# A change to a kernel

A Trainium2 kernel in Tile. Each change is traced through the code before it is run; then its result is given, and at the end why.

## The inputs

From the reference program:

~~~python
D_MODEL = 1024
BATCH = 1
SEQ = 2048
DEPTH = 2
CHUNK = 64
N_META = 16
EPS = 1e-6
N_EVEN = (DEPTH + 1) // 2
N_ODD = DEPTH // 2
CONV_W = 4
LRU_WIDTH = D_MODEL
LRU_BLOCKS = 4
LRU_BLOCK = LRU_WIDTH // LRU_BLOCKS
RG_LRU_C = 8.0
SSD_WIDTH = D_MODEL
SSD_HEAD_DIM = 64
SSD_HEADS = SSD_WIDTH // SSD_HEAD_DIM
SSD_GROUPS = 2
SSD_HPG = SSD_HEADS // SSD_GROUPS
SSD_STATE = 128
SSD_CHUNK = CHUNK
SSD_CONV_DIM = SSD_WIDTH + 2 * SSD_GROUPS * SSD_STATE
EVEN_SPLITS = (LRU_WIDTH, 2 * LRU_WIDTH, 2 * LRU_WIDTH + SSD_WIDTH,
               2 * LRU_WIDTH + SSD_WIDTH + SSD_CONV_DIM)
EVEN_IN = 2 * LRU_WIDTH + SSD_WIDTH + SSD_CONV_DIM + SSD_HEADS
EVEN_MIX = LRU_WIDTH + SSD_WIDTH
SB_HEADS = 16
SB_HEAD_DIM = D_MODEL // SB_HEADS
SB_WIDTH = SB_HEADS * SB_HEAD_DIM
SB_BLOCK = 128
ODD_IN = 4 * SB_WIDTH
kernel_name = 'hybrid_rglru_ssd_stickbreaking_meta'
~~~

The reference program's inputs, by name, type and shape:

~~~text
x: float32 [1, 2048, 1024]
meta: float32 [16, 1024]
even_norm: float32 [1, 1024]
even_w_in: float32 [1, 1024, 4624]
lru_conv_w: float32 [1, 4, 1024]
lru_conv_b: float32 [1, 1024]
lru_w_a: float32 [1, 4, 256, 256]
lru_b_a: float32 [1, 1024]
lru_w_x: float32 [1, 4, 256, 256]
lru_b_x: float32 [1, 1024]
lru_lambda: float32 [1, 1024]
ssd_conv_w: float32 [1, 4, 1536]
ssd_conv_b: float32 [1, 1536]
ssd_dt_bias: float32 [1, 16]
ssd_a_log: float32 [1, 16]
ssd_d: float32 [1, 16]
ssd_norm: float32 [1, 1024]
even_w_out: float32 [1, 2048, 1024]
odd_norm: float32 [1, 1024]
odd_w_in: float32 [1, 1024, 4096]
odd_w_out: float32 [1, 1024, 1024]
final_norm: float32 [1024]
~~~

## The kernel

This version passes the check below. Parts that the changes do not touch are left out, as marked.

~~~python
from contextlib import ExitStack
import concourse.bass as bass
import concourse.tile as tile
from concourse import mybir
from concourse.masks import make_identity
from concourse._compat import with_exitstack
F32 = mybir.dt.float32
F32R = mybir.dt.float32r
F16 = mybir.dt.float16
I32 = mybir.dt.int32
AF = mybir.ActivationFunctionType
ALU = mybir.AluOpType
# ... lines 13 to 15 left out
P = 128
D = 1024
KT = 8
NM = 16
SEQ = 2048
L = NM + SEQ
EPS = 1e-6
HEADS = 16
EXP_MASK = 0x7F800000
POOLW = (1, 3, 5, 7)
VGROUPS = ([0], [1, 2, 3, 4], [5, 6, 7, 8], [9, 10, 11, 12], [13, 14, 15, 16])
PROJ_OFF = 70.0
PROJ_STRETCH = 1.6
# ... lines 29 to 34 stand in the diff
D_MM = 0.0
D_TWO = 4
TILES = [(0, NM)] + [(NM + P * i, P) for i in range(SEQ // P)]
NT = len(TILES)
CHUNKS = [(0, 412), (412, 412), (824, 412), (1236, 412), (1648, 416)]
CW = 416
# ... lines 41 to 44 left out
class Op:
    __slots__ = ("eng", "dur", "fn", "prio", "lat", "deps", "succ", "nd", "allocs", "bufs", "fin", "ready", "seq", "rank")
class Planner:
# ... lines 48 to 51 left out
    def buf(self, tag, form=None):
        return Buf(tag, form)
    def op(self, eng, dur, fn, r=(), w=(), deps=(), prio=0.0, lat=0.0, rank=None):
        o = Op()
        o.eng, o.dur, o.fn, o.prio, o.lat = eng, dur, fn, prio, lat
        o.rank = prio if rank is None else rank
        o.succ, o.allocs, o.bufs, o.fin, o.ready, o.seq = [], [], [], None, 0.0, len(self.ops)
        ds = set(deps)
        for lst, wr in ((r, False), (w, True)):
            for b in lst:
                b, key = b if isinstance(b, tuple) else (b, None)
                if b not in o.bufs:
                    o.bufs.append(b)
                    b.users.append(o)
                    if b.first is None:
                        b.first = o
                        if b.tag is not None:
                            o.allocs.append(b)
                    else:
                        ds.add(b.first)
                st = b.state.setdefault(key, [None, []])
                if wr:
                    if st[0] is not None:
                        ds.add(st[0])
                    ds.update(st[1])
                    st[0], st[1] = o, []
                else:
                    if st[0] is not None:
                        ds.add(st[0])
                    st[1].append(o)
        ds.discard(o)
        o.deps = ds
        o.nd = len(ds)
        for x in ds:
            x.succ.append(o)
        self.ops.append(o)
        return o
    def run(self):
# ... lines 90 to 101 left out
        for o in self.ops:
            for b in o.allocs:
                if b.tag in self.fixed:
                    plan.setdefault(b.tag, []).append((o.rank, o.seq, b))
# ... lines 106 to 121 left out
        done = 0
        while done < len(self.ops):
            best = None
            for e in engs:
                c = clk[e]
                pick = None
# ... lines 128 to 134 stand in the diff
                if pick is not None and (best is None or pick[0][0] < best[0][0]):
                    best = pick
            assert best is not None, "no op can start"
            (t, _, _), o = best
            e = o.eng
            avail[e].remove(o)
            o.fin = t + o.dur + o.lat
# ... lines 142 to 150 left out
            for x in o.succ:
                x.nd -= 1
                d = 0.0 if x.eng == e and not o.lat else (self.MARGIN if x.eng == "T" else self.XLAT)
# ... lines 154 to 158 left out
def trunk_kernel(ctx: ExitStack, tc: tile.TileContext, a: dict, out: bass.AP, stop=None):
    nc = tc.nc
    V, S, G, T = nc.vector, nc.scalar, nc.gpsimd, nc.tensor
    def pool(name, bufs=1, side="left", space=None, stack=None):
        kw = dict(name=name, bufs=bufs, reuse_waits="tile")
# ... lines 164 to 177 left out
    ya_d = dram.tile([2, P, KT, L], F16, name="ya_d")
# ... lines 179 to 182 left out
    o_d = dram.tile([P, KT, SEQ], F32, name="o_d")
# ... lines 184 to 188 left out
    G.affine_select(out=tri, in_=ones, pattern=[[1, P]], compare_op=ALU.is_ge,
                    fill=0.0, base=0, channel_multiplier=-1)
    nhalf = const.tile([P, 1], F32, name="nhalf")
    V.memset(nhalf, -0.5)
    uh = slab.tile([P, KT, L], F16, name="uh")
    ul = slab.tile([P, KT, L], F16, name="ul")
    def rows(t):
        t0, n = TILES[t]
        return meta if t == 0 else x[0, t0 - NM:t0 - NM + n, :]
    def pow2_floor(dst, src):
        V.tensor_scalar(out=dst, in0=src, scalar1=1e-30, scalar2=None, op0=ALU.max)
        V.tensor_scalar(out=dst.bitcast(I32), in0=dst.bitcast(I32), scalar1=EXP_MASK,
                        scalar2=None, op0=ALU.bitwise_and)
    def rstd_of(ss, n, width, k=1.0):
        r = small.tile([P, 1], F32, name="rstd")
        V.tensor_scalar(out=r[:n], in0=ss[:n], scalar1=1.0 / (width * k * k),
                        scalar2=EPS / (k * k), op0=ALU.mult, op1=ALU.add)
        G.tensor_tensor(out=r[:n], in0=r[:n], in1=nhalf[:n], op=ALU.pow)
        return r
    def scaled_gain(p, src, name):
        row = p.tile([P, D], F32, name=name)
        nc.sync.dma_start(out=row, in_=src.rearrange("(o n) -> o n", o=1).to_broadcast([P, D]))
        m = small.tile([P, 1], F32, name="gm")
        V.tensor_reduce(out=m, in_=row, op=ALU.max, axis=AX.X, apply_absolute_value=True)
# ... lines 213 to 215 left out
        V.reciprocal(out=r, in_=p2)
        V.tensor_scalar(out=row, in0=row, scalar1=r, scalar2=512.0, op0=ALU.mult, op1=ALU.mult)
        inv = const.tile([P, 1], F32, name=name + "_inv")
        V.tensor_scalar(out=inv, in0=p2, scalar1=1.0 / 512.0, scalar2=None, op0=ALU.mult)
        return row, inv
    class WPrep:
# ... lines 222 to 224 left out
        def load(self, i):
# ... lines 226 to 229 left out
            raw = self.wp.tile([P, KT, self.width], F32, name="wraw", bufs=2)
            nc.sync.dma_start(out=raw[:, :, :n], in_=src.rearrange("(k p) c -> p k c", p=P))
            self.raws[i] = raw, n
        def scale(self, i):
            if i >= len(self.groups):
                return
            raw, n = self.raws[i]
            m = small.tile([P, 1], F32, name="wm")
            V.tensor_reduce(out=m, in_=raw[:, :, :n], op=ALU.max, axis=AX.XY, apply_absolute_value=True)
            ps = self.ps.tile([P, 1], F32, name="wps", tag="misc")
            T.matmul(ps, ones, m, start=True, stop=True)
# ... lines 241 to 249 left out
        def split(self, i):
            if i >= len(self.groups):
                return
            raw, n = self.raws.pop(i)
            s, c = self.ready[i]
            hi = self.wp.tile([P, KT, self.width], F16, name="whi", bufs=2)
            lo = self.wp.tile([P, KT, self.width], F16, name="wlo", bufs=2)
            S.activation(out=hi[:, :, :n], in_=raw[:, :, :n], func=AF.Copy, scale=s)
            V.scalar_tensor_tensor(out=lo[:, :, :n], in0=raw[:, :, :n], scalar=s, in1=hi[:, :, :n],
# ... lines 259 to 262 left out
    def mm3(ps, lhs, rhs, nk, start=True, stop=True):
        lh, ll = lhs
        rh, rl = rhs
        for k in range(nk):
            T.matmul(ps, lh(k), rh(k), start=start and k == 0, stop=False)
            T.matmul(ps, lh(k), rl(k), start=False, stop=False)
            T.matmul(ps, ll(k), rh(k), start=False, stop=stop and k == nk - 1)
# ... lines 270 to 273 left out
        V.scalar_tensor_tensor(out=e, in0=xin, scalar=-1.0, in1=xin, op0=ALU.mult, op1=ALU.max)
        S.activation(out=e, in_=e, func=AF.Exp, scale=-1.0)
        V.tensor_scalar(out=q, in0=e, scalar1=2.0, scalar2=None, op0=ALU.add)
        V.reciprocal(out=q, in_=q)
        V.tensor_tensor(out=e, in0=e, in1=q, op=ALU.mult)
        V.tensor_tensor(out=s2, in0=e, in1=e, op=ALU.mult)
        V.tensor_scalar(out=q, in0=s2, scalar1=1.0 / 17, scalar2=None, op0=ALU.mult)
        for d in (15, 13, 11, 9, 7, 5, 3):
            V.scalar_tensor_tensor(out=q, in0=q, scalar=1.0 / d, in1=s2, op0=ALU.add, op1=ALU.mult)
        V.scalar_tensor_tensor(out=q, in0=q, scalar=1.0, in1=e, op0=ALU.add, op1=ALU.mult)
        V.tensor_scalar(out=e, in0=xin, scalar1=0.0, scalar2=None, op0=ALU.max)
        V.scalar_tensor_tensor(out=dst, in0=q, scalar=2.0, in1=e, op0=ALU.mult, op1=ALU.add)
# ... lines 286 to 294 left out
        S.activation(out=hi[:, k0:k0 + 4, c0:c0 + n], in_=tr[:, :, :n], func=AF.Copy)
        V.tensor_tensor(out=lo[:, k0:k0 + 4, c0:c0 + n], in0=tr[:, :, :n],
                        in1=hi[:, k0:k0 + 4, c0:c0 + n], op=ALU.subtract)
    def normalise(src, n, grow, junk):
        ss = small.tile([P, 1], F32, name="ss")
        S.activation(out=junk[:n], in_=src[:n], func=AF.Square, accum_out=ss[:n])
        r = rstd_of(ss, n, D)
        V.scalar_tensor_tensor(out=src[:n], in0=src[:n], scalar=r[:n], in1=grow[:n],
                               op0=ALU.mult, op1=ALU.mult)
# ... lines 304 to 315 left out
    with ExitStack() as s0:
# ... lines 317 to 336 left out
        pr = p01.tile([9, D], F32, name="pr")
# ... lines 338 to 347 left out
        V.tensor_copy(out=prm, in_=tp)
# ... lines 349 to 351 left out
        V.tensor_copy(out=scv, in_=tq)
        nl = p01.tile([P, KT], F32, name="nl")
        V.tensor_scalar(out=nl, in0=prm[:, :, 7], scalar1=-1.0, scalar2=None, op0=ALU.mult)
        softplus(p01, nl, psp, "a")
        V.tensor_scalar(out=nsp, in0=psp, scalar1=-8.0, scalar2=None, op0=ALU.mult)
        V.tensor_scalar(out=psp, in0=psp, scalar1=8.0, scalar2=None, op0=ALU.mult)
# ... lines 358 to 363 left out
        ps = psA.tile([P, CW], F32, name="acc", bufs=4)
# ... lines 365 to 370 left out
        S.activation(out=xin[:, 3:3 + n], in_=ps[:, :n], func=AF.Copy, scale=cvec)
# ... lines 372 to 376 left out
        S.activation(out=dst[:, c0:c0 + n], in_=ps[:, :n], func=AF.Identity, scale=wlast, bias=bv)
# ... lines 378 to 428 left out
                        ps = psA.tile([P, CW], F32, name="acc", bufs=4)
# ... lines 430 to 484 left out
    V.tensor_scalar(out=ysc[:, KT:], in0=prm[:, :, 8], scalar1=1.0 / 1024.0, scalar2=None, op0=ALU.mult)
# ... lines 486 to 511 left out
        S.activation(out=al, in_=al, func=AF.Exp)
        V.tensor_scalar(out=al, in0=al, scalar1=-1.0, scalar2=None, op0=ALU.mult)
        V.memset(dtt[:, 0, :], 0.0)
        V.memset(da[:, 0, :], 0.0)
        for r0, ts_ in ((NM, slice(0, 1)), (P, slice(1, NT))):
# ... lines 517 to 526 left out
        T.matmul(cps, tri, daf, start=True, stop=True)
        lps = psA.tile([P, NT * HEADS], F32, name="lps", tag="misc")
        T.matmul(lps, ones, daf, start=True, stop=True)
        actf = act.rearrange("p t h -> p (t h)")
        V.tensor_copy(out=actf, in_=cps)
        S.activation(out=eac.rearrange("p t h -> p (t h)"), in_=actf, func=AF.Exp)
        S.activation(out=ela.rearrange("p t h -> p (t h)"), in_=lps, func=AF.Exp)
        dsf = dst_.rearrange("p t h -> p (t h)")
        V.tensor_tensor(out=dsf, in0=lps, in1=actf, op=ALU.subtract)
        S.activation(out=dsf, in_=dsf, func=AF.Exp)
        V.tensor_tensor(out=dsf, in0=dsf, in1=dtt.rearrange("p t h -> p (t h)"), op=ALU.mult)
# ... lines 538 to 577 left out
            m = small.tile([P, 1], F32, name="wm")
# ... lines 579 to 600 left out
                ps = psA.tile([P, CW], F32, name="acc", bufs=4)
# ... lines 602 to 616 left out
    with ExitStack() as sb:
# ... lines 618 to 658 left out
        def s1(t):
# ... lines 660 to 663 left out
            for g in range(2):
                T.matmul(gps[:n, g, :n], xs[:, 8 + g, :n], xs[:, 10 + g, :n], start=True, stop=True)
            gm = pb1.tile([P, 2, P], F32, name="gmk")
            V.tensor_tensor(out=gm[:n, :, :n], in0=gps[:n, :, :n],
                            in1=tri[:n, :n].unsqueeze(1).to_broadcast([n, 2, n]), op=ALU.mult)
            bps = qb.tile([P, 2, P], F32, name="bps", tag="gb")
            for g in range(2):
                T.transpose(bps[:n, g, :], xs[:, 8 + g, :n], ident)
            bt = b["bt"] = pb1.tile([P, 2, P], F32, name="bt")
            S.activation(out=bt[:n], in_=bps[:n], func=AF.Copy)
            X = b["X"] = pb1.tile([P, D], F32, name="X")
            for k0 in (0, 4):
                xps = qb.tile([P, 512], F32, name="tr", bufs=2)
                for k in range(4):
                    T.transpose(xps[:n, k * P:(k + 1) * P], xs[:, k0 + k, :n], ident)
                S.activation(out=X[:n, k0 * P:k0 * P + 512], in_=xps[:n], func=AF.Copy)
            xd = b["xd"] = pb1.tile([P, D], F32, name="xd")
            xe = b["xe"] = pb1.tile([P, D], F32, name="xe")
            G.tensor_tensor(out=v3(xd[:n]), in0=v3(X[:n]), in1=bc(dtt[:, t, :], n, HEADS), op=ALU.mult)
            G.tensor_tensor(out=v3(xe[:n]), in0=v3(X[:n]), in1=bc(dst_[:, t, :], n, HEADS), op=ALU.mult)
            G.tensor_tensor(out=v3(X[:n]), in0=v3(X[:n]), in1=bc(dsk, n, HEADS), op=ALU.mult)
            for g in range(4):
# ... lines 686 to 691 left out
                V.tensor_tensor(out=acr[:n, :, :n], in0=acr[:n, :, :n],
                                in1=gm[:n, g // 2, :n].unsqueeze(1).to_broadcast([n, 4, n]), op=ALU.mult)
            b["y"] = pb1.tile([P, D], F32, name="y")
        def s2(t, g):
            t0, n = TILES[t]
# ... lines 697 to 701 left out
            T.matmul(yo[:n], b["xs"][:, 10 + g, :n], st, start=True, stop=True)
            yd = qb.tile([P, 512], F32, name="sac", bufs=3)
            for e in range(8):
                T.matmul(yd[:n, 64 * e:64 * e + 64], b["acr"][2 * g + e // 4][:n, e % 4, :n],
                         b["xd"][:n, 512 * g + 64 * e:512 * g + 64 * e + 64], start=True, stop=True)
            dsp = qb.tile([P, 512], F32, name="sac", bufs=3)
            T.matmul(dsp, b["bt"][:n, g, :], b["xe"][:n, gs], start=True, stop=True)
            y = b["y"][:n, gs]
            G.tensor_tensor(out=v3(st), in0=v3(st), in1=bc(ela[:, t, hs], P, 8), op=ALU.mult)
# ... lines 711 to 718 left out
            S.activation(out=y, in_=y, func=AF.Copy, scale=r[:n])
        def s3(t):
            t0, n = TILES[t]
            b = B[t]
            b["yb"] = pb1.tile([P, 2, KT, P], F16, name="yb")
            for k0 in (0, 4):
                split_transposed(b["y"][:, k0 * P:k0 * P + 512], n, b["yb"][:, 0], b["yb"][:, 1], k0, 0, qb)
        def o_part(t, part):
            t0, n = TILES[t]
# ... lines 728 to 731 left out
            for h in range(2):
                hs = slice(512 * h, 512 * h + 512)
                mm3(b["ops"][h][:n],
                    (lambda k: y[:, 0, k, :n], lambda k: y[:, 1, k, :n]),
                    (lambda k: woh[:, 8 * part + k, hs], lambda k: wol[:, 8 * part + k, hs]),
                    KT, start=part == 0, stop=part == 1)
        def o_done(t):
            t0, n = TILES[t]
# ... lines 740 to 746 left out
            normalise(h1, n, g1row, pb1.tile([P, D], F16, name="jkb"))
        def u_part(t):
            t0, n = TILES[t]
            for k0 in (0, 4):
                split_transposed(B[t]["h"][:, k0 * P:k0 * P + 512], n, uh, ul, k0, t0, qb)
# ... lines 752 to 778 left out
    if stop == "B":
# ... lines 780 to 782 left out
        nc.sync.dma_start(out=a["dbg_uh"], in_=uh)
        nc.sync.dma_start(out=a["dbg_ul"], in_=ul)
        return
    sc = ctx.enter_context(ExitStack())
    wp1 = pool("wp1", stack=sc)
    pc = pool("pc", stack=sc)
    qc = pool("qc", space=PSUM, stack=sc)
    sc.enter_context(tc.manual_schedule())
# ... lines 791 to 809 stand in the diff
    FIXED = ("kk", "vv", "qt", "sg", "wraw", "whi", "wlo", "carry", "wt", "op", "hl", "tb", "e", "em", "wm", "hm", "tm", "vz")
    def alloc(b):
        shape, dt, pl = SHAPE[b.tag]
        if b.form is not None:
            name, shape, dt = b.form
            return pl.tile(shape, dt, name=name, tag=b.tag, bufs=BUFS[b.tag])
        return pl.tile(shape, dt, name=b.tag, bufs=BUFS[b.tag])
    sd = Planner(BUFS, alloc, FIXED)
    slab_b = sd.buf(None)
    od_b = sd.buf(None)
    inj_b = sd.buf(None)
    def mmt(n, k=1):
        return k * (n / 2400.0 + 0.0025)
    def act_t(n, psum=True, ap=False):
        return n * 0.000833 + (0.051 if psum else 0.093) + (0.093 if ap else 0.0)
    def dve_t(n, ap=False):
        return n * 0.00104 + 0.068 + (0.06 if ap else 0.0)
# ... lines 827 to 830 left out
    def wprep(i, prio):
        raw, ps, hi, lo = sd.buf("wraw"), sd.buf("acc"), sd.buf("whi"), sd.buf("wlo")
        st = {}
        def load():
            nc.sync.dma_start(out=raw.t, in_=wg[i].rearrange("(k p) c -> p k c", p=P))
        def amax():
            st["m"] = small.tile([P, 1], F32, name="wm")
            V.tensor_reduce(out=st["m"], in_=raw.t, op=ALU.max, axis=AX.XY, apply_absolute_value=True)
        def sm():
            T.matmul(ps.t[:, 0:1], ones, st["m"], start=True, stop=True)
# ... lines 841 to 844 left out
            V.reciprocal(out=s, in_=p2)
            V.tensor_scalar(out=s, in0=s, scalar1=16384.0, scalar2=None, op0=ALU.mult)
            c = st["c"] = small.tile([P, 1], F32, name="wc", bufs=8)
            V.tensor_scalar(out=c, in0=p2, scalar1=inv1, scalar2=1.0 / 16384.0, op0=ALU.mult, op1=ALU.mult)
        def fh():
# ... lines 850 to 856 stand in the diff
        sd.op("S", 1.04, fh, r=[raw], w=[hi], deps=[o3], prio=prio - 3 - WPRI)
        o4 = sd.op("V", 1.2, fl, r=[raw, hi], w=[lo], deps=[o3], prio=prio - 3 - WPRI)
        return hi, lo, st, o4
    def mm_slices(ps, lw, rw, kts, n, prio, r, total):
        for s0 in range(0, total, 2):
            def f(s0=s0):
                mm3(ps.t[:, :n], (lambda k: lw[0](s0 + k), lambda k: lw[1](s0 + k)),
                    (lambda k: rw[0](s0 + k), lambda k: rw[1](s0 + k)), 2,
                    start=s0 == 0, stop=s0 == total - 2)
            sd.op("T", mmt(n, 6), f, r=r, w=[ps], prio=prio + 0.3 * s0)
    pairs = {}
    def build_proj(p):
        d = pairs[p] = {"q": {}, "g": {}, "kk": sd.buf("kk"), "vv": sd.buf("vv")}
        base = TP * (p - 1) + PROJ_OFF
        pos = lambda x: base + x * PROJ_STRETCH
        whs = [wprep(4 * p + i, pos(21.5 * i)) for i in range(4)]
        def chunk(hi, lo, c0, n, prio):
            ps = sd.buf("acc")
            mm_slices(ps, (lambda k: hi.t[:, k, :], lambda k: lo.t[:, k, :]),
# ... lines 876 to 905 stand in the diff
        for gix, tg in enumerate(VGROUPS):
            pr = pos(21.5 + 4.6 * gix)
            ps = sd.buf("acc")
# ... lines 909 to 919 stand in the diff
            def fl(ps=ps, n=n, g0=g0, g1=g1):
                V.scalar_tensor_tensor(out=vv.t[:n, 1, g0:g1, :],
                                       in0=ps.t[:n, :(g1 - g0) * P].rearrange("p (a b) -> p a b", b=P), scalar=DN,
                                       in1=vv.t[:n, 0, g0:g1, :], op0=ALU.mult, op1=ALU.subtract)
            sd.op("S", act_t(P * len(tg)), fh, r=[ps], w=[(vv, gix)], prio=pr + 5 - EVAC)
            sd.op("V", dve_t(P * len(tg)), fl, r=[ps], w=[(vv, gix)], prio=pr + 5 - EVAC)
# ... lines 926 to 940 stand in the diff
            scl["cz"] = pc.tile([P, 1], F32, name="cz", bufs=3)
            V.tensor_scalar(out=scl["cz"], in0=ck["c"], scalar1=cq["c"], scalar2=2.0 ** 29, op0=ALU.mult, op1=ALU.mult)
            scl["ncz"] = pc.tile([P, 1], F32, name="ncz", bufs=3)
            V.tensor_scalar(out=scl["ncz"], in0=scl["cz"], scalar1=-1.0, scalar2=None, op0=ALU.mult)
            scl["co"] = pc.tile([P, 1], F32, name="co", bufs=3)
            V.tensor_scalar(out=scl["co"], in0=cv["c"], scalar1=2.0, scalar2=None, op0=ALU.mult)
        d["scl_op"] = sd.op("V", 0.4, fs, deps=[whs[0][3], whs[1][3], whs[2][3]], prio=pos(43))
        for ci in range(4):
# ... lines 949 to 960 stand in the diff
            ps = chunk(hi4, lo4, NM + 512 * ci, 512, pr)
            sg = d["g"][ci] = sd.buf("sg")
            def fa(ps=ps, sg=sg):
                S.activation(out=sg.t, in_=ps.t, func=AF.Sigmoid, scale=cg["c"])
            def fv(ps=ps, sg=sg):
                V.scalar_tensor_tensor(out=sg.t, in0=ps.t, scalar=cg["c"], in1=sg.t, op0=ALU.mult, op1=ALU.mult)
            sd.op("S", act_t(512, ap=True), fa, r=[ps], w=[sg], prio=pr + 5 - EVAC)
            sd.op("V", dve_t(512, ap=True), fv, r=[ps], w=[sg], prio=pr + 5 - EVAC)
    def kkeys(lo_, hi_):
        return [ci for ci, (c0, n) in enumerate(CHUNKS) if c0 < hi_ and c0 + n > lo_]
    def build_attn(p):
        d = pairs[p]
        kk, vv, scl = d["kk"], d["vv"], d["scl"]
        units = []
        for i in range(4):
            for m in range(i, -1, -1):
                units.append((i, NM + 512 * m, m == i))
# ... lines 978 to 980 left out
        base = TP * p
        start, x = [], 0.0
        for u in units:
            start.append(base + x / tot * TP)
            x += 0.08 if u[1] == 0 else full[u[2]]
        start.append(base + TP)
        carry = {}
        opb = {}
        def zmul(zp, hds, i, j, ks):
            k, qt = kk.t, d["q"][i].t
            qs = slice(P * j, P * j + P)
            for hd in hds:
                T.matmul(zp(hd), qt[:, hd, qs], k[:, hd, ks], start=True, stop=False)
            for hd in hds:
                hp = slice(64 * hd, 64 * hd + 64)
                T.matmul(zp(hd), qt[hp, 2, qs], k[hp, hd, ks], start=False, stop=True)
        def zr(i, k0, k1):
            return [(kk, c) for c in kkeys(k0, k1)] + [(d["q"][i], 0), (d["q"][i], 2)]
        def zstep(ui, j, prio, tb):
            i, k0, diag = units[ui]
            wd = P * (j + 1) if diag else 512
            zp, e, wt, hl = sd.buf("zp"), sd.buf("e"), sd.buf("wt"), sd.buf("hl")
            cin = None if diag else carry[ui - 1]
            nb = wd // P
            def hlv():
                return hl.t[:, :4 * wd].rearrange("p (h s k) -> p h s k", h=2, s=2)
            def fz():
                zmul(lambda hd: zp.t[:, hd, :wd], (0, 1), i, j, slice(k0, k0 + wd))
            def fe():
                S.activation(out=e.t[:, :, :wd], in_=zp.t[:, :, :wd], func=AF.Sigmoid, scale=scl["ncz"])
            def fw():
                S.activation(out=wt.t[:, :, :wd], in_=zp.t[:, :, :wd], func=AF.Sigmoid, scale=scl["cz"])
            def fp():
                if diag:
                    G.memset(e.t[:, :, wd:wd + 1], 0.0)
                else:
                    G.tensor_copy(out=e.t[:, :, wd], in_=cin.t[:, 2 * j:2 * j + 2])
            def fs(hd):
                er = e.t[:, hd, :wd][:, ::-1]
# ... lines 1020 to 1022 left out
                else:
                    V.tensor_tensor_scan(out=er, data0=er, data1=zero.to_broadcast([P, wd]),
                                         initial=cin.t[:, 2 * j + hd:2 * j + hd + 1], op0=ALU.mult, op1=ALU.max)
            def fm(en, hd):
                en.tensor_tensor(out=wt.t[:, hd, :wd], in0=wt.t[:, hd, :wd], in1=e.t[:, hd, 1:wd + 1], op=ALU.mult)
            def fh():
                S.activation(out=hlv()[:, :, 0], in_=wt.t[:, :, :wd], func=AF.Copy, scale=32768.0)
            def fl():
                V.scalar_tensor_tensor(out=hlv()[:, :, 1], in0=wt.t[:, :, :wd], scalar=32768.0, in1=hlv()[:, :, 0],
                                       op0=ALU.mult, op1=ALU.subtract)
            def fd():
                dst = tb.t.rearrange("p h s m q -> p (h s m) q")
                nc.sync.dma_start_transpose(out=dst[:, :4 * nb, P * (j % 2):P * (j % 2) + P], in_=hl.t[:, :4 * wd])
            cr = [] if diag else [(cin, j)]
            sd.op("T", mmt(wd, 4), fz, r=zr(i, k0, k0 + wd), w=[zp], deps=[d["scl_op"]], prio=prio)
            sd.op("S", act_t(2 * wd, ap=True), fe, r=[zp], w=[(e, 0), (e, 1)], prio=prio + 1)
            sd.op("S", act_t(2 * wd, ap=True), fw, r=[zp], w=[(wt, 0), (wt, 1)], prio=prio + 1)
            sd.op("G", 0.05 if diag else 0.13, fp, r=cr, w=[(e, 2)], prio=prio + 1)
            for hd in range(2):
                sd.op("V", dve_t(wd, ap=not diag), lambda hd=hd: fs(hd), r=cr, w=[(e, hd)], prio=prio + 2)
            for hd in range(2):
                if 2 * j + hd in POOLW:
                    sd.op("G", wd * 0.0021 + 0.16, lambda hd=hd: fm(G, hd), r=[(e, hd), (e, 2)], w=[(wt, hd)], prio=prio + 2)
                else:
                    sd.op("V", dve_t(wd), lambda hd=hd: fm(V, hd), r=[(e, hd), (e, 2)], w=[(wt, hd)], prio=prio + 2)
            if k0 > NM:
                co = carry[ui]
                def fc():
                    G.tensor_copy(out=co.t[:, 2 * j:2 * j + 2], in_=e.t[:, :, 0])
                sd.op("G", 0.13, fc, r=[(e, 0), (e, 1)], w=[(co, j)], prio=prio + 2)
            else:
                def fc():
                    G.tensor_copy(out=inj[:, i % 2, 2 * j:2 * j + 2, NM], in_=e.t[:, :, 0])
# ... lines 1056 to 1062 stand in the diff
                for hd in range(2):
                    T.matmul(op.t[64 * hd:64 * hd + 64, js], vv.t[:kn, vi, vt, 64 * hd:64 * hd + 64], src(hd, wi),
                             start=first and q == 0, stop=last and q == 2)
        def pv_step(ui, jp, prio, tb):
            i, k0, diag = units[ui]
            op = opb[i]
            v0 = (k0 - NM) // P + 1
            def src(hd, wi, nb, m, c0, n):
                return tb.t.rearrange("p h s m q -> p (h s m) q")[:, (2 * hd + wi) * nb + m, c0:c0 + n]
            for m0 in (0, 2):
                ms = [m for m in (m0, m0 + 1) if not diag or m <= 2 * jp + 1]
                if not ms:
                    continue
# ... lines 1076 to 1081 left out
                def fp(blocks=blocks):
                    for m, j0, nj in blocks:
                        nb = j0 + 1 if diag else 4
                        pv_block(op, lambda hd, wi: src(hd, wi, nb, m, P * (j0 % 2), P * nj), j0, nj, P, v0 + m,
                                 diag and m == 0 and j0 == 0, False)
                vg = {g for m in ms for g, tg in enumerate(VGROUPS) if v0 + m in tg}
                sd.op("T", sum(3 * (P * nj / 2400.0 + 0.028) for _, _, nj in blocks), fp,
                      r=[(tb, 0), (tb, 1)] + [(vv, g) for g in vg], w=[op], prio=prio)
        def mstep(ui, prio):
            i = units[ui][0]
            wm, em, zp = sd.buf("wm"), sd.buf("em"), sd.buf("zp")
            ev = lambda: em.t.rearrange("p (j h) b -> p h j b", h=2)
            wv = lambda: wm.t.rearrange("p (j h) b -> p h j b", h=2)
            zv = lambda: zp.t[:, :, :4 * NM].rearrange("p h (j b) -> p h j b", b=NM)
            def f0():
                G.memset(em.t[:, :, NM:NM + 1], 0.0)
            def fz():
                for j in range(4):
                    zmul(lambda hd: zp.t[:, hd, NM * j:NM * j + NM], (0, 1), i, j, slice(0, NM))
            def fe():
                S.activation(out=ev()[:, :, :, 0:NM], in_=zv(), func=AF.Sigmoid, scale=scl["ncz"])
            def fw():
                S.activation(out=wv(), in_=zv(), func=AF.Sigmoid, scale=scl["cz"])
            def fs():
                ef = em.t.rearrange("p a b -> p (a b)")[:, ::-1]
                V.tensor_tensor_scan(out=ef, data0=ef, data1=inj[:, i % 2].rearrange("p a b -> p (a b)")[:, ::-1],
                                     initial=0.0, op0=ALU.mult, op1=ALU.max)
            def fm():
                V.tensor_tensor(out=wm.t, in0=wm.t, in1=em.t[:, :, 1:NM + 1], op=ALU.mult)
            sd.op("G", 0.05, f0, w=[(em, 2)], prio=prio)
            sd.op("T", 0.4, fz, r=zr(i, 0, NM), w=[zp], deps=[d["scl_op"]], prio=prio)
            sd.op("S", act_t(128, ap=True), fe, r=[zp], w=[(em, 0)], prio=prio + 1)
            sd.op("S", act_t(128, ap=True), fw, r=[zp], w=[wm], prio=prio + 1)
            sd.op("V", dve_t(136), fs, r=[(inj_b, (i % 2, x)) for x in range(4)] + [(em, 2)], w=[(em, 0)], prio=prio + 2)
            sd.op("V", dve_t(128), fm, r=[(em, 0), (em, 2)], w=[wm], prio=prio + 2)
            hm, tm = sd.buf("hm"), sd.buf("tm")
            part = lambda x: hm.t.rearrange("p (j s x c) -> p j s x c", s=2, x=2, c=32)[:, :, :, x]
            wide = lambda: wm.t.rearrange("p (j o h) b -> p j o (h b)", o=1, h=2).to_broadcast([P, 4, 2, 32])
            def fh():
                S.activation(out=part(0), in_=wide(), func=AF.Copy, scale=32768.0)
            def fl():
                for s_ in range(2):
                    V.scalar_tensor_tensor(out=part(1)[:, :, s_], in0=wm.t.rearrange("p (j h) b -> p j (h b)", h=2),
                                           scalar=32768.0, in1=part(0)[:, :, s_], op0=ALU.mult, op1=ALU.subtract)
            def ft():
                nc.sync.dma_start_transpose(out=tm.t, in_=hm.t)
            def fp():
# ... lines 1129 to 1143 stand in the diff
                mstep(ui, t0)
                continue
            if u[2]:
                opb[u[0]] = sd.buf("op")
            if u[1] > NM:
                carry[ui] = sd.buf("carry")
            span = start[ui + 1] - t0
            pos = [0.0, 0.1, 0.3, 0.6, 1.0] if u[2] else [0.0, 0.25, 0.5, 0.75, 1.0]
            for jp in range(2):
                tb = sd.buf("tb")
                for j in (2 * jp, 2 * jp + 1):
                    zstep(ui, j, t0 + pos[j] * span, tb)
                pv_step(ui, jp, t0 + pos[2 * jp + 1] * span + PV_LAG, tb)
    def build_out():
        base = TP * 8 + D_OFF
        oform = ("ohl", [P, 2, KT, P], F32R)
        w1 = {x: sd.buf("u" + x, ("w1" + x, [P, KT, D], F32R)) for x in "hl"}
        w1r = sd.buf("vv", ("w1r", [P, 2, D], F32))
        slots = [(w1r, 0), (w1r, 1)] + [(sd.buf("wraw", ("w1s", [P, 1, D], F32)), 0) for _ in range(6)]
        for k, (b, o) in enumerate(slots):
            def load(k=k, b=b, o=o):
                nc.sync.dma_start(out=b.t[:, o], in_=w_out1[k * P:(k + 1) * P, :])
            def fh(k=k, b=b, o=o):
                S.activation(out=w1["h"].t[:, k, :], in_=b.t[:, o], func=AF.Copy)
# ... lines 1168 to 1174 stand in the diff
        fgain = [sd.buf("sg") for _ in range(2)]
        for h in range(2):
# ... lines 1177 to 1183 stand in the diff
            raw, ohl = sd.buf("wraw"), first if t < D_TWO else rest[(t - D_TWO) % 4]
            hb, jk = [sd.buf(x, ("h1" + x, [P, 512], F32)) for x in ("whi", "wlo")], sd.buf("og", ("junk", [P, 2, 512], F16))
            st = {}
            def o3(ohl, i):
                return ohl.t[:, i]
            def ld1(t=t, raw=raw):
                nc.sync.dma_start(out=raw.t, in_=o_d[:, :, P * t:P * t + P])
            def fh(raw=raw, ohl=ohl):
# ... lines 1192 to 1202 stand in the diff
                hs = slice(512 * h, 512 * h + 512)
                ps = sd.buf("acc")
                for s0 in range(0, KT, 2):
                    def f(s0=s0, ps=ps, hs=hs, ohl=ohl):
                        mm3(ps.t, (lambda k: o3(ohl, 0)[:, s0 + k, :], lambda k: o3(ohl, 1)[:, s0 + k, :]),
                            (lambda k: w1["h"].t[:, s0 + k, hs], lambda k: w1["l"].t[:, s0 + k, hs]), 2,
                            start=s0 == 0, stop=s0 == KT - 2)
                    sd.op("T", mmt(512, 6), f, w=[ps], prio=pr + D_MM + 5 * h + s0 * 0.5,
                          r=[(ohl, 0), (ohl, 1)] + [(w1[x], s0 + k) for x in "hl" for k in range(2)])
                def fa(ps=ps, b=hb[h]):
                    V.tensor_tensor(out=b.t, in0=b.t, in1=ps.t, op=ALU.add)
                def fq(b=hb[h], jk=jk, h=h, st=st):
# ... lines 1215 to 1217 left out
                sd.op("V", dve_t(512), fa, r=[ps], w=[hb[h]], prio=pr + 6 + 5 * h - EVAC)
                oq = sd.op("S", 0.6, fq, r=[hb[h]], w=[(jk, h)], prio=pr + 6 + 5 * h - EVAC)
# ... lines 1220 to 1223 left out
            def fg_(st=st):
                G.tensor_tensor(out=st["r"], in0=st["r"], in1=nhalf, op=ALU.pow)
            o2 = sd.op("V", 0.2, fr, deps=[oq], r=[(jk, 0), (jk, 1)], prio=pr + 11 - EVAC)
            og_ = sd.op("G", 0.46, fg_, deps=[o2], prio=pr + 11 - EVAC)
            for h in range(2):
                def fn(b=hb[h], st=st, h=h):
                                        V.scalar_tensor_tensor(out=b.t, in0=b.t, scalar=st["r"], in1=fgain[h].t,
                                           op0=ALU.mult, op1=ALU.mult)
# ... lines 1232 to 1238 stand in the diff
            build_proj(p + 1)
        build_attn(p)
    build_out()
    sd.run()
_INS = ['x', 'meta', 'even_norm', 'even_w_in', 'lru_conv_w', 'lru_conv_b', 'lru_w_a', 'lru_b_a',
        'lru_w_x', 'lru_b_x', 'lru_lambda', 'ssd_conv_w', 'ssd_conv_b', 'ssd_dt_bias',
# ... lines 1245 to 1265 left out
~~~

## The check

Each version is built for the chip and then run in the instruction-level simulator with its race detector on. The run must end, and the outputs must be finite and agree with the reference within bounds. A version can fail by a data race, a semaphore race, a deadlock, NaN or inf, wrong values, a read of memory that it has not written, or a refusal by the build. The simulator fills memory that was never written with NaN and refuses most reads of bytes that still belong to an earlier tile. Tile gives a tile its slot at its first write; tiles of one tag take their slots in the order in which the code first writes them, while other ready work may be reordered; a deadlock over slots is found when the kernel is built.

## Change 1, to the kernel above

~~~diff
--- before.py
+++ after.py
@@ -29,6 +29,8 @@
 TP = 143.0
 PV_LAG = 12.0
 TR_LAT = 2.2
+TR_T = 1.5
+DMA_T = 0.65
 EVAC = 400.0
 WPRI = 60.0
 D_OFF = 0.0
@@ -128,7 +130,7 @@
                 for o in avail[e]:
                     t = max(o.ready, slot_time(o)) if o.allocs else o.ready
                     if t == inf:
-                        continue
+                        return
                     k = (max(t, c), o.prio, o.seq)
                     if pick is None or k < pick[0]:
                         pick = (k, o)
@@ -791,19 +793,29 @@
     onehot = pc.tile([P, 512], F32, name="onehot")
     V.memset(onehot[:, 0:384], 0.0)
     V.tensor_copy(out=onehot[:, 384:512], in_=ident)
+    um = pc.tile([P, 2, KT, 32], F16, name="um")
+    for i, u in enumerate((uh, ul)):
+        G.tensor_copy(out=um[:, i].rearrange("p k (o n) -> p k o n", o=2),
+                      in_=u[:, :, 0:NM].rearrange("p k (o n) -> p k o n", o=1).to_broadcast([P, KT, 2, NM]))
+    hmask = pc.tile([32, P], F16, name="hmask")
+    G.memset(hmask, 1.0)
+    G.affine_select(out=hmask[:, 0:64], in_=hmask[:, 0:64], pattern=[[0, 64]], compare_op=ALU.is_ge, fill=0.0,
+                    base=NM - 1, channel_multiplier=-1)
+    G.affine_select(out=hmask[:, 64:P], in_=hmask[:, 64:P], pattern=[[0, 64]], compare_op=ALU.is_ge, fill=0.0,
+                    base=-NM, channel_multiplier=1)
     inj = pc.tile([P, 2, 8, NM + 1], F32, name="inj")
     V.memset(inj, 0.0)
     zero = pc.tile([P, 1], F32, name="zero")
     V.memset(zero, 0.0)
     DN = 2.0 ** -16
     SP = "SP"
-    BUFS = dict(zp=2, op=1, acc=3, wt=2, e=2, wm=2, em=2, hm=1, tm=1, vz=2, hl=2, tb=3, og=1, sth=2, stl=2,
+    BUFS = dict(zp=2, op=1, acc=3, wt=2, e=2, wm=2, em=2, hm=1, tm=1, vz=2, hl=2, tb=3, og=1, stl=2,
                 qt=4, kk=2, vv=2, sg=4, wraw=2, whi=2, wlo=2, carry=3, uh=1, ul=1)
     SHAPE = dict(zp=([P, 2, 512], F32, qc), op=([P, 512], F32, qc), acc=([P, 512], F32, qc),
                  wt=([P, 2, 512], F32, pc), e=([P, 2, 513], F32, pc), wm=([P, 8, NM], F32, pc),
                  em=([P, 8, NM + 1], F32, pc), hm=([P, 512], F16, pc),
                  tm=([P, 4, P], F16, pc), vz=([P, P], F16, pc), hl=([P, 2048], F16, pc), tb=([P, 2, 2, 4, 256], F16, pc),
-                 og=([P, 512], F32, pc), sth=([P, 512], F16, pc), stl=([P, 512], F16, pc),
+                 og=([P, 512], F32, pc), stl=([P, 512], F16, pc),
                  qt=([P, 3, 512], F16, pc), kk=([P, 2, L], F16, pc), vv=([P, 2, NT, P], F16, pc),
                  sg=([P, 512], F32, pc), wraw=([P, KT, P], F32, wp1), whi=([P, KT, P], F16, wp1),
                  wlo=([P, KT, P], F16, wp1), carry=([P, 8], F32, pc), uh=(None, None, slab), ul=(None, None, slab))
@@ -850,7 +862,7 @@
             S.activation(out=hi.t, in_=raw.t, func=AF.Copy, scale=st["s"])
         def fl():
             V.scalar_tensor_tensor(out=lo.t, in0=raw.t, scalar=st["s"], in1=hi.t, op0=ALU.mult, op1=ALU.subtract)
-        o = sd.op(SP, 0.06, load, w=[raw], prio=prio - 12, lat=4.0)
+        o = sd.op(SP, DMA_T - 0.1, load, w=[raw], prio=prio - 12, lat=4.0)
         o1 = sd.op("V", 1.14, amax, r=[raw], prio=prio - 6 - WPRI)
         o2 = sd.op("T", 0.1, sm, w=[ps], deps=[o1], prio=prio - 4 - WPRI)
         o3 = sd.op("V", 0.9, sc_, r=[ps], prio=prio - 4 - WPRI)
@@ -876,30 +888,26 @@
                       (lambda k: uh[:, k, c0:c0 + n], lambda k: ul[:, k, c0:c0 + n]), None, n, prio,
                       [hi, lo, slab_b], KT)
             return ps
-        def evac(ps, n, prio, lo_buf, lo_ap, lo_key=None):
-            h = sd.buf("sth")
+        def evac(ps, n, prio, hi_buf, hi_key, hi_ap, lo_buf, lo_key, lo_ap):
             def fh():
-                S.activation(out=h.t[:, :n], in_=ps.t[:, :n], func=AF.Copy, scale=DN)
+                S.activation(out=hi_ap(), in_=ps.t[:, :n].rearrange("p (o n) -> p o n", o=1).to_broadcast([P, 2, n]),
+                             func=AF.Copy, scale=DN)
             def fl():
-                V.scalar_tensor_tensor(out=lo_ap(), in0=ps.t[:, :n], scalar=DN, in1=h.t[:, :n],
+                V.scalar_tensor_tensor(out=lo_ap(), in0=ps.t[:, :n], scalar=DN, in1=hi_ap()[:, 0],
                                        op0=ALU.mult, op1=ALU.subtract)
-            sd.op("S", act_t(n), fh, r=[ps], w=[h], prio=prio - EVAC)
-            sd.op("V", dve_t(n), fl, r=[ps, h], w=[(lo_buf, lo_key)], prio=prio - EVAC)
-            return h
+            sd.op("S", act_t(2 * n), fh, r=[ps], w=[(hi_buf, hi_key)], prio=prio - EVAC)
+            sd.op("V", dve_t(n), fl, r=[ps, (hi_buf, hi_key)], w=[(lo_buf, lo_key)], prio=prio - EVAC)
         kk = d["kk"]
         hi, lo, st, _ = whs[0]
         for ci, (c0, n) in enumerate(CHUNKS):
             pr = pos(4.3 * ci)
             ps = chunk(hi, lo, c0, n, pr)
             l = sd.buf("stl")
-            h = evac(ps, n, pr + 5, l, lambda l=l, n=n: l.t[:, :n])
-            def fd(h=h, l=l, c0=c0, n=n):
-                k = kk.t
-                nc.sync.dma_start(out=k[0:64, 0, c0:c0 + n], in_=h.t[0:64, :n])
-                nc.sync.dma_start(out=k[64:P, 0, c0:c0 + n], in_=l.t[0:64, :n])
-                nc.sync.dma_start(out=k[0:64, 1, c0:c0 + n], in_=l.t[64:P, :n])
-                nc.sync.dma_start(out=k[64:P, 1, c0:c0 + n], in_=h.t[64:P, :n])
-            sd.op(SP, 0.24, fd, r=[h, l], w=[(kk, ci)], prio=pr + 5, lat=2.5)
+            evac(ps, n, pr + 5, kk, ci, lambda c0=c0, n=n: kk.t[:, :, c0:c0 + n], l, None, lambda l=l, n=n: l.t[:, :n])
+            def fd(l=l, c0=c0, n=n):
+                nc.sync.dma_start(out=kk.t[64:P, 0, c0:c0 + n], in_=l.t[0:64, :n])
+                nc.sync.dma_start(out=kk.t[0:64, 1, c0:c0 + n], in_=l.t[64:P, :n])
+            sd.op(SP, 2 * DMA_T, fd, r=[l], w=[(kk, ci)], prio=pr + 5 - EVAC, lat=2.5)
         ck = st
         hi2, lo2, cv, o4 = whs[1]
         vv = d["vv"]
@@ -909,11 +917,15 @@
             for ti, t in enumerate(tg):
                 def f(ti=ti, t=t, ps=ps):
                     t0, n = TILES[t]
+                    if t == 0:
+                        mm3(ps.t[:32, :P], (lambda k: um[:, 0, k], lambda k: um[:, 1, k]),
+                            (lambda k: hi2.t[:, k, :], lambda k: lo2.t[:, k, :]), KT)
+                        return
                     mm3(ps.t[:n, P * ti:P * ti + P],
                         (lambda k: uh[:, k, t0:t0 + n], lambda k: ul[:, k, t0:t0 + n]),
                         (lambda k: hi2.t[:, k, :], lambda k: lo2.t[:, k, :]), KT)
                 sd.op("T", mmt(P, 24), f, r=[hi2, lo2, slab_b], w=[ps], prio=pr + ti)
-            n, g0, g1 = TILES[tg[0]][1], tg[0], tg[-1] + 1
+            n, g0, g1 = 32 if gix == 0 else P, tg[0], tg[-1] + 1
             def fh(ps=ps, n=n, g0=g0, g1=g1):
                 S.activation(out=vv.t[:n, 0, g0:g1, :], in_=ps.t[:n, :(g1 - g0) * P].rearrange("p (a b) -> p a b", b=P),
                              func=AF.Copy, scale=DN)
@@ -926,15 +938,9 @@
             if gix == 0:
                 vz = d["vz"] = sd.buf("vz")
                 def fz(vz=vz):
-                    G.memset(vz.t, 0.0)
-                def fd(vz=vz):
-                    for h in range(2):
-                        for c in range(4):
-                            r0 = 32 * c + NM * h
-                            nc.sync.dma_start(out=vz.t[r0:r0 + NM, 64 * h:64 * h + 64],
-                                              in_=vv.t[:NM, c // 2, 0, 64 * h:64 * h + 64])
-                sd.op("G", 0.1, fz, w=[(vz, 1)], prio=pr)
-                sd.op(SP, 0.5, fd, r=[(vv, 0), (vz, 1)], w=[(vz, 0)], prio=pr + 5, lat=4.0)
+                    for c in range(4):
+                        V.tensor_tensor(out=vz.t[32 * c:32 * c + 32], in0=vv.t[:32, c // 2, 0, :], in1=hmask, op=ALU.mult)
+                sd.op("V", 0.9, fz, r=[(vv, 0)], w=[vz], prio=pr + 5)
         hi3, lo3, cq, _ = whs[2]
         scl = d["scl"] = {}
         def fs():
@@ -949,12 +955,11 @@
             pr = pos(44.5 + 5.2 * ci)
             ps = chunk(hi3, lo3, NM + 512 * ci, 512, pr)
             qt = d["q"][ci] = sd.buf("qt")
-            h = evac(ps, 512, pr + 5, qt, lambda qt=qt: qt.t[:, 2, :], 2)
-            def fd(h=h, qt=qt):
-                for hd in range(2):
-                    for s0 in (0, 64):
-                        nc.sync.dma_start(out=qt.t[s0:s0 + 64, hd, :], in_=h.t[64 * hd:64 * hd + 64])
-            sd.op(SP, 0.24, fd, r=[h], w=[(qt, 0)], prio=pr + 5, lat=2.5)
+            evac(ps, 512, pr + 5, qt, 0, lambda qt=qt: qt.t[:, 0:2, :], qt, 2, lambda qt=qt: qt.t[:, 2, :])
+            def fd(qt=qt):
+                nc.sync.dma_start(out=qt.t[64:P, 0, :], in_=qt.t[0:64, 0, :])
+                nc.sync.dma_start(out=qt.t[0:64, 1, :], in_=qt.t[64:P, 1, :])
+            sd.op(SP, 2 * DMA_T, fd, w=[(qt, 0)], prio=pr + 5 - EVAC, lat=2.5)
         hi4, lo4, cg, _ = whs[3]
         for ci in range(4):
             pr = pos(65.3 + 5.2 * ci)
@@ -1056,7 +1061,7 @@
                 sd.op("G", 0.13, fc, r=[(e, 0), (e, 1)], w=[(inj_b, (i % 2, j))], prio=prio + 2)
             sd.op("S", act_t(2 * wd, psum=False), fh, r=[(wt, 0), (wt, 1)], w=[(hl, 0)], prio=prio + 3)
             sd.op("V", dve_t(2 * wd), fl, r=[(wt, 0), (wt, 1), (hl, 0)], w=[(hl, 1)], prio=prio + 3)
-            sd.op(SP, 1.5, fd, r=[(hl, 0), (hl, 1)], w=[(tb, j % 2)], prio=prio + 3, lat=TR_LAT)
+            sd.op(SP, TR_T, fd, r=[(hl, 0), (hl, 1)], w=[(tb, j % 2)], prio=prio + 3, lat=TR_LAT)
         def pv_block(op, src, j0, nj, kn, vt, first, last):
             js = slice(P * j0, P * (j0 + nj))
             for q, (vi, wi) in enumerate(((0, 0), (1, 0), (0, 1))):
@@ -1129,15 +1134,15 @@
                 T.matmul(opb[i].t, d["vz"].t, tm.t.rearrange("p j q -> p (j q)"), start=False, stop=True)
             sd.op("S", act_t(256, psum=False), fh, r=[wm], w=[(hm, 0)], prio=prio + 3)
             sd.op("V", 2 * dve_t(128), fl, r=[wm, (hm, 0)], w=[(hm, 1)], prio=prio + 3)
-            sd.op(SP, 1.3, ft, r=[(hm, 0), (hm, 1)], w=[tm], prio=prio + 3, lat=TR_LAT - 0.4)
-            sd.op("T", 0.22, fp, r=[tm, (d["vz"], 0), (d["vz"], 1)], w=[opb[i]], prio=prio + PV_LAG)
+            sd.op(SP, TR_T, ft, r=[(hm, 0), (hm, 1)], w=[tm], prio=prio + 3, lat=TR_LAT - 0.4)
+            sd.op("T", 0.22, fp, r=[tm, d["vz"]], w=[opb[i]], prio=prio + PV_LAG)
             og, op, sg = sd.buf("og"), opb[i], d["g"][i]
             def fo():
                 V.scalar_tensor_tensor(out=og.t, in0=op.t, scalar=scl["co"], in1=sg.t, op0=ALU.mult, op1=ALU.mult)
             def fd():
                 nc.sync.dma_start(out=o_d[:, p, 512 * i:512 * i + 512], in_=og.t)
             sd.op("V", dve_t(512, ap=True), fo, r=[op, sg], w=[og], prio=prio + PV_LAG)
-            sd.op(SP, 0.06, fd, r=[og], w=[(od_b, (p, i))], prio=prio + PV_LAG, lat=2.5)
+            sd.op(SP, DMA_T - 0.1, fd, r=[og], w=[(od_b, (p, i))], prio=prio + PV_LAG, lat=2.5)
         for ui, u in enumerate(units):
             t0 = start[ui]
             if u[1] == 0:
@@ -1168,7 +1173,7 @@
             def fl(k=k, b=b, o=o):
                 V.tensor_tensor(out=w1["l"].t[:, k, :], in0=b.t[:, o], in1=w1["h"].t[:, k, :].bitcast(F32),
                                 op=ALU.subtract)
-            sd.op(SP, 0.06, load, w=[(b, o)], prio=base - 300 + k, lat=4.0, rank=base - 60 + k)
+            sd.op(SP, DMA_T - 0.1, load, w=[(b, o)], prio=base - 300 + k, lat=4.0, rank=base - 60 + k)
             sd.op("S", 0.95, fh, r=[(b, o)], w=[(slab_b, None), (w1["h"], k)], prio=base - EVAC + k)
             sd.op("V", 1.13, fl, r=[(b, o), (w1["h"], k)], w=[(w1["l"], k)], prio=base - EVAC + k)
         first = sd.buf("kk", oform)
@@ -1177,7 +1182,7 @@
             def lg(h=h):
                 src = a["final_norm"][512 * h:512 * h + 512]
                 nc.sync.dma_start(out=fgain[h].t, in_=src.rearrange("(o n) -> o n", o=1).to_broadcast([P, 512]))
-            sd.op(SP, 0.06, lg, w=[fgain[h]], prio=base - 100, lat=3.0, rank=base - 40)
+            sd.op(SP, DMA_T - 0.1, lg, w=[fgain[h]], prio=base - 100, lat=3.0, rank=base - 40)
         rest = [sd.buf(x, oform) for x in ("kk", "vv", "vv")] + [first]
         for t in range(SEQ // P):
             pr = base - 50 + 11 * t
@@ -1192,11 +1197,11 @@
                 S.activation(out=o3(ohl, 0), in_=raw.t, func=AF.Copy)
             def fl(raw=raw, ohl=ohl):
                 V.tensor_tensor(out=o3(ohl, 1), in0=raw.t, in1=o3(ohl, 0).bitcast(F32), op=ALU.subtract)
-            sd.op(SP, 0.06, ld1, r=[(od_b, (p, t // 4)) for p in range(8)], w=[raw], prio=pr - 30, lat=3.5, rank=pr)
+            sd.op(SP, DMA_T - 0.1, ld1, r=[(od_b, (p, t // 4)) for p in range(8)], w=[raw], prio=pr - 30, lat=3.5, rank=pr)
             for h in range(2):
                 def ld2(t=t, b=hb[h], h=h):
                     nc.sync.dma_start(out=b.t, in_=h1_d[NM + P * t:NM + P * t + P, 512 * h:512 * h + 512])
-                sd.op(SP, 0.06, ld2, w=[hb[h]], prio=pr - 20, lat=3.0, rank=pr)
+                sd.op(SP, DMA_T - 0.1, ld2, w=[hb[h]], prio=pr - 20, lat=3.0, rank=pr)
             sd.op("S", 0.95, fh, r=[raw], w=[(ohl, 0)], prio=pr - EVAC, rank=pr)
             sd.op("V", 1.13, fl, r=[raw, (ohl, 0)], w=[(ohl, 1)], prio=pr - EVAC)
             for h in range(2):
@@ -1232,7 +1237,7 @@
                 def fo(t=t, b=hb[h], h=h):
                     nc.sync.dma_start(out=out[0, P * t:P * t + P, 512 * h:512 * h + 512], in_=b.t)
                 sd.op("V", dve_t(512), fn, r=[fgain[h]], w=[hb[h]], deps=[og_], prio=pr + 11 - EVAC)
-                sd.op(SP, 0.06, fo, r=[hb[h]], prio=pr + 12, lat=3.0)
+                sd.op(SP, DMA_T - 0.1, fo, r=[hb[h]], prio=pr + 12, lat=3.0)
     build_proj(0)
     for p in range(8):
         if p < 7:
~~~

### Trace

1. Hunks in order.
- Constants: adds `TR_T` and `DMA_T`.
- `Planner.run`: in the scan of `avail[e]`, `continue` on `t == inf` becomes `return`.
- Setup: adds `um` [128,2,8,32] F16 and `hmask` [32,128] F16 in `pc`. Tag `sth` leaves `BUFS` and `SHAPE`.
- `wprep` load: planned duration 0.55.
- `evac` and the kk chunks: ScalarE writes both halves of `kk` directly, and two DMAs replace four.
- vv group 0: 32 rows through `um`.
- `vz`: a masked VectorE multiply replaces the memset and the DMAs.
- qt: ScalarE writes `qt[:, 0:2]`, followed by two DMAs.
- The rest: planner durations, and the read key of `vz`.

2. New operands in the setup. `um[:, i]` is [128,8,32], viewed as [128,8,2,16]. The source `u[:, :, 0:NM]`, broadcast over `o`, has the same shape. Both lie in SBUF, so GpSimd may access them. `hmask` columns 0..63 keep rows where 15 - p >= 0, which is p 0..15. Columns 64..127 keep p - 16 >= 0, which is p 16..31. Per partition, `um` takes 2*8*32*2 = 1024 bytes and `hmask` 256, while `sth` gave back 2*1024. Space shrinks.

3. Is a `sth` buffer still requested? `evac` no longer calls `sd.buf("sth")`, and both callers pass their own buffers. No printed use is left.

4. kk, first chunk, c0=0, n=412. `fh` writes `kk.t[:, :, 0:412]` from a PSUM read broadcast twice, with F16 going to SBUF. `fl` reads `hi_ap()[:, 0]` on all partitions. `fd` then overwrites `kk[64:P, 0]` with `l[0:64]` and `kk[0:64, 1]` with `l[64:P]`. Could the DMA land before `fl` reads `kk[64:P, 0]`? `fl` declares r=(kk,ci) and `fd` declares w=(kk,ci), so the planner orders them, and `fd` also reads `l`, which `fl` produces. The final layout is half 0 = (h0, l0) and half 1 = (l1, h1), equal to the old four DMAs. The last chunk (1648, 416) ends at 2064 = L, in bounds.

5. qt. `fh` fills planes 0 and 1 with h. The DMAs copy `qt[0:64, 0]` to `qt[64:P, 0]`, and `qt[64:P, 1]` to `qt[0:64, 1]`. That gives plane 0 = (h0, h0) and plane 1 = (h1, h1), as before. Source and destination partitions are disjoint, and neither DMA reads what the other writes. `fl` reads plane 0 under key 0 before the DMA op writes key 0. This holds.

6. vv group 0 and vz. The stationary operand `um[:, 0, k]` is [128,32], the moving one [128,128], and the output is `ps.t[:32, :P]`. `n` = 32, so `vv.t[:32, 0:2, 0, :]` is fully written before `fz` reads it. Rows 0..15 and 16..31 both hold the meta tokens. Each `fz` trip (c = 0..3) writes `vz.t[32c:32c+32]`. Both inputs start at partition 0, one quadrant, so the hazard the Trainium skill's VectorE page describes for inputs in different quadrants does not arise. The masked result puts head 0 on rows 32c..+15, columns 0..63, and head 1 on rows 32c+16..+31, columns 64..127, as the old DMAs did. The four trips cover all 128 rows, so removing the memset leaves no hole. `fp` reads `d["vz"]` with key None, matching w=[vz].

7. Now the planner line. The scan is:
`t = max(o.ready, slot_time(o)) if o.allocs else o.ready`
`if t == inf: return`.
Question: can a ready op have an infinite slot time? The `slot_time` body is left out. Infinity is tested only here, and one unbounded term is a slot whose previous holder has not yet been planned to release it.

8. First trip of `while done < len(self.ops)`. Ops with `nd` = 0 include every `load` of `wprep`: `sd.op(SP, DMA_T - 0.1, load, w=[raw], ...)` has no deps, and `raw` is a fresh buffer each time. There are 8 projections with 4 weight groups each, so 32 such loads, plus the `wraw` buffers of `build_out`. `wraw=2`. Loads 3 to 32 cannot start before a slot of `wraw` is released to them, so likely no finite time exists for them. Under the old code these were skipped by `continue`. Now the first one met ends `run` entirely.

9. Could the scan avoid meeting them? It visits every `o in avail[e]` for every engine before it picks. One blocked op is enough, whatever its priority. Even if `slot_time` gave finite values on trip one, both `wraw` slots would be taken after two loads. The third load is then ready while neither slot has been released, because the release needs VectorE and ScalarE ops still to be planned. The method therefore leaves at `done` 0 or within a few ops of it.

10. Does anything emit the rest? `run` returns from inside the loop, so neither later trips nor any code after the loop runs. `assert best is not None` is also bypassed, so the build is not stopped there. `sd.run()` is the last statement of the stage. In the printed lines `out` is written only by `fo` in `build_out`: `nc.sync.dma_start(out=out[0, P * t:P * t + P, ...], in_=b.t)`, a planned op at the far end of the chain. It depends on `fn`, the `acc` matmuls, `ohl`, and `o_d` loads from all eight pairs. None of these is emitted, whichever of the possible stopping points applies.

11. Is a hang likely instead? Omitted ops omit their waits with them. What was emitted before (stages A and B, the `um` and `hmask` setup) has its producers. Any op emitted by the planner had its predecessors emitted first, so nothing waits on a missing increment. No instruction reads the missing results either, so an on-chip read of unwritten bytes has no printed site.

12. Weighing. The kk, qt, vv and vz rewrites keep values and order. The `return` drops the whole of the last stage on every schedule. The output tensor keeps its initial fill, which is NaN for never-written memory. The forecast is a run that ends with NaN in the output. Less likely, the unwritten output is reported as an unwritten read or as plain wrong values.

Verdict before the run: it produces NaN or inf (chance of passing: 2 in 100).

### Result

The version produced NaN or inf.

~~~text
output 0 (1, 2048, 1024): relative error nan (under 2e-2 is asked for); farthest at (0, 0, 0): nan for 0.23380838334560394; 2097152 of 2097152 elements are not finite
~~~

## Trying a fix

Steps 7 to 10 found this: `return` under `t == inf` ends `Planner.run` early. The message fits: all 2097152 elements of output 0, shape (1, 2048, 1024), are not finite, so `fo` wrote none of them. The scan must skip a blocked op and go on.

~~~diff
--- before.py
+++ after.py
@@ -131,5 +131,5 @@
                     t = max(o.ready, slot_time(o)) if o.allocs else o.ready
                     if t == inf:
-                        return
+                        continue
                     k = (max(t, c), o.prio, o.seq)
                     if pick is None or k < pick[0]:
~~~

With `continue`, an op without a free slot is passed over until its tag's earlier holders are planned, so the loop runs to `len(self.ops)` and `fo` stores every tile of `out`. The assertion again guards against a schedule with no startable op. What remains is risk from the rewritten `kk`, `qt` and `vz` paths, which the early exit kept from running; steps 4 to 6 find their layouts and order sound, so a pass is likely. Chance of passing: 92 in 100.

The patched version passed the check.

The run confirms that `continue` cures the fault: with it every planned op is emitted and the output agrees with the reference. It takes back the `return` line alone and keeps the rest of the change; it adds no order and drops no overlap, and no other printed place needs mending. The forecast's reason for a blocked op rests on the left-out `slot_time`. The `kk`, `qt` and `vz` rewrites passed only together, and the patched version was not run on a chip.

## Why change 1 failed

The rule that decides is the code's own control flow, together with the check's NaN fill. In `Planner.run` an infinite time means "not now", and one blocked op must not end the scan for the others. Before the change `continue` kept to this, and `assert best is not None` caught a schedule in which nothing could start; `return` leaves before that line. The fault would reach a chip too: the output would never be written and would hold whatever was there (not run).

The trace in hindsight. The forecast was right. Steps 7 to 10 decided it, and their conclusion holds. Steps 7 and 8 rest on the left-out body of `slot_time`. Step 9 narrows that gap, though the exact stopping point stays unknown. Step 12 says too much where it has `return` drop the whole of the last stage: the set-up of that stage is emitted, as step 11 says, and only the planned ops from the early exit on are lost.

Recounted: `um` takes 2*8*32*2 = 1024 bytes per partition, `hmask` 256, and `sth` gave back 2*1024 bytes. The last chunk ends at 1648 + 416 = 2064.

The result settles step 12's doubt between NaN, an unwritten-read report and finite wrong values, and step 11's question of a hang. The patched version keeps the kk, qt, vv and vz rewrites and passes, so the conclusions of steps 4 to 6 hold in the simulator. The trace named no second fault, and the run showed none.

To carry over. When a change touches the control flow of a build-time scheduler that emits the instructions, check that a skip for an op that is merely not ready has not become an exit, and that every op, the output store above all, is still emitted.
